# A change to a kernel

A Trainium2 kernel in Tile for eight cores. Each change is traced through the code before it is run; then its result is given, and at the end why.

## The inputs

From the reference program:

~~~python
D_MODEL = 1024
BATCH = 1
SEQ = 256
DEPTH = 2
CHUNK = 64
N_EVEN = (DEPTH + 1) // 2
N_ODD = DEPTH // 2
EPS = 1e-6
ADA_SCALE = 0.5
MIX_WIDTH = D_MODEL
POOL_WIDTH = MIX_WIDTH // 2
POOL_WINDOWS = (2, 4, 8, 16)
N_POOL = len(POOL_WINDOWS)
POOL_GROUP = POOL_WIDTH // N_POOL
S5_WIDTH = MIX_WIDTH - POOL_WIDTH
S5_GROUP = 16
S5_GROUPS = S5_WIDTH // S5_GROUP
S5_STATE = 64
S5_DT_MIN = 1e-3
S5_DT_MAX = 1e-1
M2_INNER = 2 * D_MODEL
M2_HEADDIM = 64
M2_HEADS = M2_INNER // M2_HEADDIM
M2_GROUPS = 8
M2_HPG = M2_HEADS // M2_GROUPS
M2_STATE = 128
M2_CONV = 4
M2_BC = M2_GROUPS * M2_STATE
M2_CONV_DIM = M2_INNER + 2 * M2_BC
M2_PROJ = M2_INNER + M2_CONV_DIM + M2_HEADS
M2_DT_MIN = 1e-3
M2_DT_MAX = 1e-1
FFN_HIDDEN = 2816
N_EXPERTS = 8
TOP_K = 2
EXPERT_HIDDEN = 3584
kernel_name = "hybrid_pool_s5_ssd_moe_streaming_trunk"
~~~

## The kernel

This version passes the check below. Parts that the changes do not touch are left out, as marked.

~~~python
import contextlib
import math
import ml_dtypes
import numpy as np
import concourse.bass as bass
from concourse import mybir
from concourse.kernels.custom_comms.mesh import (
    tile_mesh_allgather_device,
    tile_mesh_alltoall_device,
)
F32 = mybir.dt.float32
BF16 = mybir.dt.bfloat16
I32 = mybir.dt.int32
U32 = mybir.dt.uint32
AF = mybir.ActivationFunctionType
OP = mybir.AluOpType
AX = mybir.AxisListType
PSUM = bass.MemoryType.PSUM
RG = [list(range(8))]
P = 128
T = 256
D = 1024
ND = 8
EPS = 1e-6
CAP = 128
MAGIC = 12582912.0
def input_shard_spec():
    A = ("core_a", "core_b", "hbm")
# ... lines 29 to 68 left out
    cf = np.zeros((4, 4 + 512 + 2 + P), np.float32)
# ... lines 70 to 84 left out
    return ca.astype(bf), cb.astype(bf), cf, band.astype(bf), inv, np.arange(8, dtype=np.float32).reshape(8, 1)
def kernel(tc, ins, outs):
# ... lines 87 to 89 left out
    V, S, G, PE, Q = nc.vector, nc.scalar, nc.gpsimd, nc.tensor, nc.sync
# ... lines 91 to 98 left out
    with (
        tc.tile_pool(name="const", bufs=1) as cp,
        tc.tile_pool(name="slots", bufs=17) as sp,
        tc.tile_pool(name="big", bufs=4) as bp,
        tc.tile_pool(name="psum", bufs=8, space=PSUM) as pp,
        contextlib.ExitStack() as stack,
        contextlib.ExitStack() as stack_m,
    ):
        uid = [0]
        def nm(s):
            uid[0] += 1
            return f"{s}_{uid[0]}"
        def ps(shape, dt=F32):
            n = nm("ps")
            return pp.tile(shape, dt, name=n, tag="ps")
        def slot(shape, dt=BF16):
            n = nm("slot")
            return sp.tile(shape, dt, name=n, tag="slot")
        def big(shape, dt=BF16):
            n = nm("big")
            return bp.tile(shape, dt, name=n, tag="big")
        cur = [None]
        def phase(name):
            stack.close()
            cur[0] = stack.enter_context(tc.tile_pool(name=name, bufs=1))
        def keep(shape, dt, name):
            return cp.tile(shape, dt, name=name, tag=name)
        def cst(shape, dt, name):
            return cur[0].tile(shape, dt, name=name, tag=name)
        def wk(shape, dt, tag, bufs=2):
            return cur[0].tile(shape, dt, name=nm(tag), tag=tag, bufs=bufs)
        def uk(shape, dt, tag, bufs=1):
            return cp.tile(shape, dt, name=nm(tag), tag=tag, bufs=bufs)
# ... lines 132 to 134 left out
        def evac(out, in_):
            evac_i[0] += 1
            if evac_i[0] % 2:
                return V.tensor_copy(out=out, in_=in_)
            act_last[0] = S.copy(out=out, in_=in_)
            return act_last[0]
        def in_order(inst, before):
            tc.add_manual_dep(
                inst.ins,
                before.ins.name,
                mybir.DependencyInfo(mybir.DependencyClass.NoSync, mybir.DependencyReason.DATA),
                reason="engine_order",
            )
        def table(func, before):
            t = S.preload_act_table(func)
            in_order(t, before)
            return t
        todo = []
        def later(nbytes, fn):
            todo.append((nbytes, fn))
        def gated(inst, gate):
            if gate is not None:
                tc.add_manual_dep(
                    inst.ins,
                    gate.ins.name,
                    mybir.DependencyInfo(mybir.DependencyClass.Sync, mybir.DependencyReason.DATA),
                    reason="load_gate",
                )
        def release(gate, budget):
            left = budget * 1e6
            while todo and left > 0:
                n, fn = todo.pop(0)
                left -= n
                gated(fn(), gate)
# ... lines 169 to 173 left out
        S.dma_start(out=ca[:], in_=ca_d[:, :])
        S.dma_start(out=lam[:, 0, :], in_=ins["s5_lam_re"][0].rearrange("(k g) p -> k (g p)", k=2))
        S.dma_start(out=lam[:, 1, :], in_=ins["s5_lam_im"][0].rearrange("(k g) p -> k (g p)", k=2))
# ... lines 177 to 188 left out
        G.dma_start(out=sb[:, 0], in_=ins["s5_b_re"][0].rearrange("(k g) p h -> (g p) k h", k=2))
        G.dma_start(out=sb[:, 1], in_=ins["s5_b_im"][0].rearrange("(k g) p h -> (g p) k h", k=2))
        sc = cst([64, 2, 64], BF16, "sc")
        G.dma_start(out=sc[:, 0], in_=ins["s5_c_re"][0].rearrange("g h p -> (g h) p"))
        G.dma_start(out=sc[:, 1], in_=ins["s5_c_im"][0].rearrange("g h p -> (g h) p"))
# ... lines 194 to 203 left out
        G.dma_start(out=r2[0:1, 0:64], in_=ins["s5_d"][:, :])
        G.dma_start(out=r2[0:1, 64:128], in_=ins["pool_scale"][:, :])
# ... lines 206 to 210 left out
        cf = keep([4, 646], F32, "cf")
# ... lines 212 to 257 left out
        ada_a1, ada_b1 = slot([P, 3072]), slot([P, 3072])
# ... lines 259 to 261 left out
        w_ma = slot([P, ND, 512])
# ... lines 263 to 265 left out
        w_mo = slot([P, 2, D])
        later(5e5, lambda: Q.dma_start(out=w_mo[:], in_=ins["m2_w_out"][0].rearrange("(k p) f -> p k f", p=P)))
        wg_v = ins["moe_w_gate"][0, 0].rearrange("(d p) c -> p d c", p=P)
        wu_v = ins["moe_w_up"][0, 0].rearrange("(d p) c -> p d c", p=P)
        wd_v = ins["moe_w_down"][0, 0].rearrange("(k p) f -> p k f", p=P)
        first_pass = {"g": [], "u": [], "d": []}
        def expert_loads(put, store):
            for q in range(7):
                for key, v in (("g", wg_v), ("u", wu_v)):
                    def go(hf, key=key, v=v, q=q):
                        if hf == 0:
                            store[key].append(slot([P, ND, 512]))
                        return Q.dma_start(out=store[key][q][:, hf * 4 : hf * 4 + 4, :], in_=v[:, hf * 4 : hf * 4 + 4, q * 512 : (q + 1) * 512])
                    put(5e5, lambda go=go: go(0))
                    put(5e5, lambda go=go: go(1))
            for q in range(7):
                def god(hf, q=q):
                    if hf == 0:
                        store["d"].append(slot([P, 4, D]))
                    return Q.dma_start(out=store["d"][q][:, hf * 2 : hf * 2 + 2, :], in_=wd_v[:, q * 4 + hf * 2 : q * 4 + hf * 2 + 2, :])
                put(5e5, lambda god=god: god(0))
                put(5e5, lambda god=god: god(1))
        expert_loads(later, first_pass)
        def rsqrt_steps(x_ap, shape, mul, tag, box):
            v = wk(shape, F32, tag + "_v")
            V.tensor_scalar(out=v[:], in0=x_ap, scalar1=mul, scalar2=EPS, op0=OP.mult, op1=OP.add)
            yield
            yi = wk(shape, I32, tag + "_i")
            V.tensor_scalar(out=yi[:], in0=v[:].bitcast(I32), scalar1=1, scalar2=None, op0=OP.logical_shift_right)
            yield
            y = wk(shape, F32, tag + "_y", bufs=4)
            V.tensor_scalar(out=y[:].bitcast(I32), in0=yi[:], scalar1=-1.0, scalar2=float(0x5F3759DF), op0=OP.mult, op1=OP.add)
            yield
            for _ in range(2):
# ... lines 300 to 302 left out
                t2 = wk(shape, F32, tag + "_t2")
                V.scalar_tensor_tensor(out=t2[:], in0=t[:], scalar=-0.5, in1=v[:], op0=OP.mult, op1=OP.mult)
                yield
                y2 = wk(shape, F32, tag + "_y", bufs=4)
                V.scalar_tensor_tensor(out=y2[:], in0=t2[:], scalar=1.5, in1=y[:], op0=OP.add, op1=OP.mult)
                yield
                y = y2
            box.append(y)
        def warm(n):
            o = ps([P, 512])
            for _ in range(n):
                PE.matmul(o[:, 0:384], lhsT=ident, rhs=ca[:, 0:384], start=True, stop=True)
        def transpose(out, in_, idn):
            PE.transpose(out, in_, idn)
        mod = [keep([P, 48], F32, f"mod{l}") for l in range(2)]
        gain = [keep([P, 4, 8], F32, f"gain{l}") for l in range(2)]
        gates = []
        def mod_mul(blocks):
            mp = ps([P, 512])
            for j, w in enumerate(blocks):
                PE.matmul(mp[:, j : j + 1], lhsT=w, rhs=cT[:], start=True, stop=True)
            return mp
        def mod_send(tag, mp, n):
            mine = keep([P, n], F32, "mm" + tag)
            g = V.tensor_copy(out=mine[:], in_=mp[:, 0:n])
            every = keep([P, 8, n], F32, "me" + tag)
            gates.append(g)
            tile_mesh_allgather_device(tc, every[:], mine[:], "R p f -> S p R f", replica_groups=RG)
            return every
        def blocks_of(t, n):
            return [t[:, j * 128 : (j + 1) * 128] for j in range(n)]
        def mod_recv(every, l, lo, n):
            m = mod[l][:, lo : lo + n]
            V.tensor_reduce(out=m, in_=every[:].rearrange("p r f -> p f r"), op=OP.add, axis=AX.X)
            V.tensor_add(out=m, in0=m, in1=adab[:, l, lo : lo + n])
        def norm_scale(l, i):
            V.scalar_tensor_tensor(out=gain[l][:, 2 * i, :], in0=mod[l][:, 8 + 24 * i : 16 + 24 * i], scalar=1.0, in1=ng[:, l, 2 * i, :], op0=OP.add, op1=OP.mult)
        def branch_gate(l, i):
            V.tensor_mul(out=gain[l][:, 2 * i + 1, :], in0=mod[l][:, 16 + 24 * i : 24 + 24 * i], in1=ng[:, l, 2 * i + 1, :])
        manual = tc.manual_schedule(engines={mybir.EngineType.DVE, mybir.EngineType.Activation, mybir.EngineType.PE, mybir.EngineType.Pool})
        stack_m.enter_context(manual)
        MUL, ADD, SUB = OP.mult, OP.add, OP.subtract
        TWO_PI = 6.283185
        cps = ps([P, 512])
        PE.matmul(cps[:, 0:1], lhsT=c_row[:], rhs=ones[0:1, 0:1], start=True, stop=True)
        lp_ = ps([P, 512], BF16)
        for i in range(2):
            transpose(lp_[:, 2 * i : 2 * i + 2], lam[:, i, :], ident[0:2, 0:2])
        cT = keep([P, 1], BF16, "cT")
        cth = keep([P, 2], F32, "cth")
        S.activation(cth[:, 0:1], cps[:, 0:1], AF.Tanh, scale=0.5)
        V.tensor_scalar(out=cth[:, 1:2], in0=cth[:, 0:1], scalar1=0.5, scalar2=0.5, op0=MUL, op1=ADD)
        V.tensor_mul(out=cT[:], in0=cth[:, 1:2], in1=cps[:, 0:1])
        mpa = mod_mul(blocks_of(ada_a, 16))
        sq = cst([P, 16, 2], F32, "sq")
        stp, lr, li, t0, t1, t2, phi, mag, aph, cs_, sn, den, fr, fi, e0, e1 = (sq[:, i, :] for i in range(16))
        S.activation(stp, lst[:], AF.Exp)
        ss = cst([P, 2], F32, "ss")
        xn = big([P, 2, D])
        S.activation(xn[:, 0, :], x_tok[:, 0, :], AF.Square, accum_out=ss[:, 0:1])
        V.tensor_scalar(out=lr, in0=lp_[:, 0:2], scalar1=-1e-4, scalar2=None, op0=OP.min)
        V.tensor_copy(out=li, in_=lp_[:, 2:4])
        V.scalar_tensor_tensor(out=xn[:, 1, :], in0=x_tok[:, 1, :], scalar=1.0, in1=x_tok[:, 1, :], op0=MUL, op1=MUL, accum_out=ss[:, 1:2])
        mine_a = keep([P, 16], F32, "mma")
        V.tensor_copy(out=mine_a[:], in_=mpa[:, 0:16])
        tabs = slot([P, 3, 512], F32)
        ang, rnd, aab = (tabs[:, i, :] for i in range(3))
        trig = slot([P, 2, 512])
        cosT, sinT = trig[:, 0, :], trig[:, 1, :]
        ev_a = keep([P, 8, 16], F32, "mea")
        tile_mesh_allgather_device(tc, ev_a[:], mine_a[:], "R p f -> S p R f", replica_groups=RG)
        for fn in soon_:
            fn()
        def interleave(*gens):
            live = list(gens)
            while live:
                for g in list(live):
                    try:
                        next(g)
                    except StopIteration:
                        live.remove(g)
        def newton(box):
            yield from rsqrt_steps(ss[:], [P, 2], 1.0 / D, "rs0", box)
# ... lines 386 to 403 left out
        box = []
        interleave(newton(box), phases())
        rs0 = box[0]
        S.activation(mag, t0, AF.Exp)
        S.activation(sn, phi, AF.Sin, scale=TWO_PI)
        S.activation(cs_, aph, AF.Sin, scale=-TWO_PI, bias=epsc[:, 1:2])
        for i in range(2):
            gt = V.tensor_scalar(out=xn[:, i, :], in0=x_tok[:, i, :], scalar1=rs0[:, i : i + 1], scalar2=None, op0=MUL)
            if i == 0:
                release(gt, 3.3)
        pt = ps([P, 512], BF16)
        transpose(pt[:, 0:64], r1[:], ident[0:64, 0:64])
        transpose(pt[:, 64:160], r1b[:], ident[0:96, 0:96])
        transpose(pt[:, 160:164], r2[:], ident[0:4, 0:4])
        par = keep([P, 164], F32, "par")
        V.tensor_copy(out=par[:], in_=pt[:, 0:164])
        ng = par[:, 0:64].rearrange("p (l i d) -> p l i d", l=2, i=4)
        adab = par[:, 64:160].rearrange("p (l c) -> p l c", l=2)
        s5d = par[0:64, 160:161]
        psc = par[64:128, 160:161]
        hpzs = []
        for q in range(2):
            hpz = ps([P, 4, T], BF16)
            for dd in range(4):
                for i in range(2):
                    d = 4 * q + dd
                    transpose(hpz[:, dd, i * 128 : (i + 1) * 128], xn[:, i, d * 128 : (d + 1) * 128], ident)
            hpzs.append(hpz)
        bb = cst([P, 6, 2, 16], F32, "bb")
        bbd = cst([P, 4, 64], BF16, "bbd")
        cbd = cst([64, 2, 2, P], BF16, "cbd")
        def bk(ap):
            return ap.unsqueeze(2).to_broadcast([P, 2, 16])
        def table_steps():
            for k in range(2):
                V.tensor_scalar(out=ang[:, k * T : (k + 1) * T], in0=trow, scalar1=phi[:, k : k + 1], scalar2=None, op0=MUL)
                yield
            V.tensor_scalar(out=rnd, in0=ang, scalar1=MAGIC, scalar2=MAGIC, op0=ADD, op1=SUB)
            yield
            V.tensor_sub(out=ang, in0=ang, in1=rnd)
            S.activation(sinT, ang, AF.Sin, scale=TWO_PI)
            yield
            V.scalar_tensor_tensor(out=aab, in0=ang, scalar=-1.0, in1=ang, op0=MUL, op1=OP.max)
            S.activation(cosT, aab, AF.Sin, scale=-TWO_PI, bias=epsc[:, 1:2])
            yield
        def factor_steps():
# ... lines 450 to 475 left out
            for ri in range(2):
                for k in range(2):
                    V.tensor_tensor(
                        out=bbd[:, 2 * ri + k, :].rearrange("p (g h) -> p g h", g=4),
                        in0=bb[:, 4 + ri, k, :].unsqueeze(1).to_broadcast([P, 4, 16]),
                        in1=bmask[:, k, :].unsqueeze(2).to_broadcast([P, 4, 16]),
                        op=MUL,
                    )
            yield
        h0T = big([P, ND, T])
        def h0_steps():
            mod_recv(ev_a, 0, 0, 16)
            yield
            norm_scale(0, 0)
            yield
            for q in range(2):
                for dd in range(4):
                    d = 4 * q + dd
                    if q:
                        S.activation(h0T[:, d, :], hpzs[q][:, dd, :], AF.Identity, bias=m0[:, d : d + 1], scale=g0[:, 0, d : d + 1])
                    else:
                        V.tensor_scalar(out=h0T[:, d, :], in0=hpzs[q][:, dd, :], scalar1=g0[:, 0, d : d + 1], scalar2=m0[:, d : d + 1], op0=MUL, op1=ADD)
                        yield
        m0, g0 = mod[0], gain[0]
        tb_, fs_, hs_ = table_steps(), factor_steps(), h0_steps()
        for _ in range(2):
# ... lines 502 to 507 left out
        for i in range(2):
            for k in range(2):
                V.tensor_tensor(
                    out=cbd[:, i, k, :].rearrange("c (g p) -> c g p", g=2),
                    in0=sc[:, i, :].unsqueeze(1).to_broadcast([64, 2, 64]),
                    in1=cmask[:, k, :].unsqueeze(2).to_broadcast([64, 2, 64]),
                    op=MUL,
                )
# ... lines 516 to 524 left out
        V.tensor_copy(out=bT[:].rearrange("p a b -> p (a b)"), in_=btp[:])
        u5b = cst([64, T], BF16, "u5b")
        V.tensor_copy(out=u5b[:], in_=up[:, 0:T])
        u5s = cst([64, T], F32, "u5s")
        S.copy(out=u5s[:], in_=up[:, 0:T])
        bu = slot([P, 2, 512])
        for ri in range(2):
            b_ = ps([P, 512])
            for k in range(2):
                PE.matmul(b_[:, k * T : (k + 1) * T], lhsT=bT[:, 2 * ri + k, :], rhs=u5b[:], start=True, stop=True)
            (S.copy if ri else V.tensor_copy)(out=bu[:, ri, :], in_=b_[:])
        utp = ps([P, 512])
        for i in range(2):
            for d in range(ND):
                PE.matmul(utp[:, i * 128 : (i + 1) * 128], lhsT=h0T[:, d, i * 128 : (i + 1) * 128], rhs=w_in[:, d, 64:192], start=d == 0, stop=d == ND - 1)
        ut = cst([P, 2, P], BF16, "ut")
        act_last[0] = S.copy(out=ut[:].rearrange("p i c -> p (i c)"), in_=utp[:, 0:256])
        table(AF.Gelu_apprx_tanh, act_last[0])
        pop = ps([P, 512])
# ... lines 544 to 551 left out
        def scan(z, w):
            for k in range(2):
                V.tensor_tensor_scan(
                    out=z[:, k * T : (k + 1) * T],
                    data0=mag[:, k : k + 1].to_broadcast([P, T]),
                    data1=w[:, k * T : (k + 1) * T],
                    initial=0.0,
                    op0=MUL,
                    op1=ADD,
                )
        V.tensor_mul(out=a0, in0=bur, in1=cosT)
        V.tensor_mul(out=a3, in0=bur, in1=sinT)
        V.tensor_mul(out=a1, in0=bui, in1=sinT)
        V.tensor_mul(out=a2, in0=bui, in1=cosT)
        V.tensor_add(out=wr, in0=a0, in1=a1)
        V.tensor_sub(out=wi_, in0=a2, in1=a3)
        scan(zr, wr)
        ctp = ps([P, 4, 64], BF16)
        for i in range(2):
            for k in range(2):
                transpose(ctp[:, 2 * i + k, :], cbd[:, i, k, :], ident[0:64, 0:64])
        cTm = cst([P, 6, 64], BF16, "cTm")
        S.copy(out=cTm[:, 0:2, :], in_=ctp[:, 0:2, :])
        S.activation(cTm[:, 2:4, :], ctp[:, 0:2, :], AF.Copy, scale=-1.0)
        S.activation(cTm[:, 4:6, :], ctp[:, 2:4, :], AF.Copy, scale=-1.0)
        mpb = mod_mul(blocks_of(ada_b0, 32))
        V.tensor_mul(out=pr[:, 0, :], in0=zr, in1=cosT)
        V.tensor_mul(out=pr[:, 2, :], in0=zr, in1=sinT)
        scan(zi, wi_)
        ev_b = mod_send("b", mpb, 32)
        V.tensor_mul(out=pr[:, 1, :], in0=zi, in1=sinT)
        V.tensor_mul(out=pr[:, 3, :], in0=zi, in1=cosT)
        warm(8)
        yp = ps([P, 512])
        n = 0
        for i, wsel in ((0, 0), (2, 2), (1, 1), (3, 2)):
            for k in range(2):
                PE.matmul(yp[0:64, 0:T], lhsT=cTm[:, 2 * wsel + k, :], rhs=pr[:, i, k * T : (k + 1) * T], start=n == 0, stop=n == 7)
                n += 1
        ypre = cst([64, T], F32, "ypre")
        V.scalar_tensor_tensor(out=ypre[:], in0=u5s[:], scalar=s5d, in1=yp[0:64, 0:T], op0=MUL, op1=ADD)
        yg = cst([64, T], BF16, "yg")
        gt = S.activation(yg[:], ypre[:], AF.Gelu_apprx_tanh)
        release(gt, 1.2)
        yga = cst([64, 8, T], BF16, "yga")
        tile_mesh_allgather_device(tc, yga[:], yg[:], "R p f -> S p R f", replica_groups=RG)
        pooled = cst([P, T], BF16, "pooled")
        V.tensor_mul(out=pooled[:], in0=pop[:, 0:T], in1=invc[:])
        ymix = cst([P, T], BF16, "ymix")
        ypp = ps([P, 512])
        PE.matmul(ypp[64:128, 0:T], lhsT=pool_w[:], rhs=pooled[:], start=True, stop=True)
        S.activation(ymix[64:128, :], ypp[64:128, 0:T], AF.Copy, scale=psc)
        warm(12)
        gl = ps([P, 512])
        for r in range(8):
            PE.matmul(gl[0:64, 0:T], lhsT=w_glu[:, r, :], rhs=yga[:, r, :], start=r == 0, stop=r == 7)
        sg = cst([64, T], F32, "sg")
        S.activation(sg[:], gl[0:64, 0:T], AF.Tanh, scale=0.5)
        V.tensor_scalar(out=sg[:], in0=sg[:], scalar1=0.5, scalar2=0.5, op0=MUL, op1=ADD)
        V.tensor_mul(out=ymix[0:64, :], in0=sg[:], in1=yg[:])
        def down(rs_in, pairs, between=None):
            last = None
            for d0 in range(0, ND, 2):
                o = ps([P, 512])
                for dd in range(2):
                    d = d0 + dd
                    for k, (w, a) in enumerate(pairs):
                        PE.matmul(o[:, dd * T : (dd + 1) * T], lhsT=w[:, d * 128 : (d + 1) * 128], rhs=a, start=k == 0, stop=k == len(pairs) - 1)
                if d0 == 2 and between is not None:
                    between()
                last = evac(
                    rs_in[:, :, d0 * 32 : d0 * 32 + 64].rearrange("p s (d t) -> p d s t", d=2),
                    o[:].rearrange("p (d s t) -> p d s t", d=2, s=8),
                )
            return last
        rs_in = big([P, 8, 256])
        gt = down(rs_in, [(w_out, ymix[:])])
        release(gt, 1.2)
        xT = keep([P, ND, 32], F32, "xT")
        xp = ps([P, 512], BF16)
        for d in range(ND):
            transpose(xp[:, d * 32 : (d + 1) * 32], x_own[:, d * 128 : (d + 1) * 128], ident[0:32, 0:32])
        V.tensor_copy(out=xT[:].rearrange("p d t -> p (d t)"), in_=xp[:, 0:256])
        def flat(ap):
            return ap.rearrange("p d t -> p (d t)")
        def bc_t(ap):
            return ap.unsqueeze(1).to_broadcast([P, ND, 32])
        def bc_d(ap):
            return ap.unsqueeze(2).to_broadcast([P, ND, 32])
        def exchange_reduce(rs_in, extra=False, nwarm=10):
            f = 288 if extra else 256
            rs_out = big([P, 8, f])
            tile_mesh_alltoall_device(tc, rs_out[:], rs_in[:], replica_groups=RG)
            table(AF.Sqrt, act_last[0])
            warm(nwarm)
            acc = ps([P, ND, 32])
            for r in range(8):
                PE.matmul(flat(acc[:]), lhsT=ident, rhs=rs_out[:, r, 0:256], start=r == 0, stop=r == 7)
            return acc, rs_out
        def sumsq(src):
            sqt = uk([P, ND, 32], BF16, "sqt")
            S.activation(sqt[:], src, AF.Square)
            o = ps([P, 512])
            for d in range(ND):
                PE.matmul(o[:, 0:32], lhsT=ones, rhs=sqt[:, d, :], start=d == 0, stop=d == ND - 1)
            return o[:, 0:32]
        def inv_rms(sm, n, tag):
            s = uk([P, 32], F32, tag + "s")
            act_last[0] = S.activation(s[:], sm, AF.Sqrt, scale=1.0 / n, bias=epsc[:, 0:1])
            r = uk([P, 32], F32, tag + "r")
            V.reciprocal(out=r[:], in_=s[:])
            return r
        def add_branch(acc, gain, pre=None):
            sm = sumsq(acc[:])
            ga = uk([P, ND, 32], F32, "ga")
            V.tensor_tensor(out=ga[:], in0=acc[:], in1=bc_d(gain), op=OP.mult)
            if pre is not None:
                sv = uk([P, 32], F32, "sv")
                V.tensor_mul(out=sv[:], in0=sm, in1=pre[:])
                V.tensor_mul(out=sv[:], in0=sv[:], in1=pre[:])
                sm = sv[:]
            r = inv_rms(sm, D, "ra")
            if pre is not None:
                r2_ = uk([P, 32], F32, "r2_")
                V.tensor_mul(out=r2_[:], in0=r[:], in1=pre[:])
                r = r2_
            t = uk([P, ND, 32], F32, "tb")
            V.tensor_tensor(out=t[:], in0=ga[:], in1=bc_t(r[:]), op=OP.mult)
            V.tensor_add(out=flat(xT[:]), in0=flat(xT[:]), in1=flat(t[:]))
        def modulated(gain, shift, budget, func, nwarm=14):
            sm = sumsq(xT[:])
            xg = uk([P, ND, 32], F32, "xg")
            V.tensor_tensor(out=xg[:], in0=xT[:], in1=bc_d(gain), op=OP.mult)
            r = inv_rms(sm, D, "rm")
            table(func, act_last[0])
            t = uk([P, ND, 32], F32, "tc")
            V.tensor_tensor(out=t[:], in0=xg[:], in1=bc_t(r[:]), op=OP.mult)
            h = uk([P, ND, 32], BF16, "hown", bufs=2)
            gt = V.tensor_tensor(out=h[:], in0=t[:], in1=bc_d(shift), op=OP.add)
            release(gt, budget)
            ha = big([P, 8, 256])
            tile_mesh_allgather_device(tc, ha[:], flat(h[:]), "R p f -> S p R f", replica_groups=RG)
            warm(nwarm)
            return ha
        acc, _ = exchange_reduce(rs_in)
        mod_recv(ev_b, 0, 16, 32)
        branch_gate(0, 0)
        norm_scale(0, 1)
        branch_gate(0, 1)
        add_branch(acc, g0[:, 1, :])
        ha = modulated(g0[:, 2, :], m0[:, 24:32], 3.2, AF.Silu, nwarm=0)
        ev_c = mod_send("c", mod_mul(blocks_of(ada_a1, 24) + blocks_of(ada_b1, 24)), 48)
        warm(8)
        hpf = keep([4, 4], F32, "hpf")
        V.tensor_copy(out=hpf[:, 0:3], in_=hp[:])
        S.activation(hpf[:, 3:4], hpf[:, 1:2], AF.Exp)
        drh = keep([4, 2], F32, "drh")
        V.tensor_scalar(out=drh[:], in0=cf[0:4, 516:518], scalar1=hpf[:, 2:3], scalar2=None, op0=OP.mult)
        cvp = ps([P, 4, 8], BF16)
        for b in range(4):
            transpose(cvp[:, b, 0:5], cvr[:, b * 128 : (b + 1) * 128], ident[0:5, 0:5])
        cv = keep([P, 4, 5], F32, "cv")
        V.tensor_copy(out=cv[:], in_=cvp[:, :, 0:5])
        mnp = ps([P, 512], BF16)
        transpose(mnp[:, 0:2], m2n[:], ident[0:2, 0:2])
        m2ng = keep([P, 2], F32, "m2ng")
        V.tensor_copy(out=m2ng[:], in_=mnp[:, 0:2])
        dps = ps([P, 512])
        PE.matmul(dps[:, 0:2], lhsT=cf[0:4, 518:646], rhs=drh[:], start=True, stop=True)
        dcol = keep([P, 2], F32, "dcol")
        V.tensor_copy(out=dcol[:], in_=dps[:, 0:2])
        cdg = slot([P, 16, P])
        for k in range(4):
            for b in range(4):
                V.tensor_scalar(out=cdg[:, 4 * k + b, :], in0=ident, scalar1=cv[:, b, k : k + 1], scalar2=None, op0=OP.mult)
        phase("ph1")
        def hd(ha, d):
            return ha[:, :, d * 32 : (d + 1) * 32]
        act = cst([P, 3, T], BF16, "ffn_act")
        for b, w in ((0, 128), (1, 128), (2, 96)):
            gp, upz = ps([P, 512]), ps([P, 512])
            for o, wt in ((gp, w_fg), (upz, w_fu)):
                for d in range(ND):
                    PE.matmul(o[0:w, 0:T], lhsT=wt[:, d, b * 128 : b * 128 + w], rhs=hd(ha, d), start=d == 0, stop=d == ND - 1)
            gs = wk([P, T], F32, "gs")
            S.activation(gs[0:w, :], gp[0:w, 0:T], AF.Silu)
            V.tensor_mul(out=act[0:w, b, :], in0=gs[0:w, :], in1=upz[0:w, 0:T])
        rs_in = big([P, 8, 256])
        gt = down(rs_in, [(w_fd[:, 0, :], act[:, 0, :]), (w_fd[:, 1, :], act[:, 1, :]), (w_fd[0:96, 2, :], act[0:96, 2, :])])
        release(gt, 1.2)
        mod_recv(ev_c, 1, 0, 48)
        for i in range(2):
            norm_scale(1, i)
            branch_gate(1, i)
        acc, _ = exchange_reduce(rs_in)
        add_branch(acc, g0[:, 3, :])
        m1, g1 = mod[1], gain[1]
        ha = modulated(g1[:, 0, :], m1[:, 0:8], 5.0, AF.Softplus)
        phase("ph2")
        asel = cst([4, 516], F32, "asel")
        V.tensor_scalar(out=asel[:], in0=cf[0:4, 0:516], scalar1=hpf[:, 3:4], scalar2=-1.0, op0=OP.mult, op1=OP.mult)
        xbc = cst([P, 4, 3 + T], BF16, "xbc")
        V.memset(xbc[:, :, 0:3], 0.0)
        def proj(o, wt, lo, n):
            for d in range(ND):
                PE.matmul(o, lhsT=wt[:, d, lo : lo + n], rhs=hd(ha, d), start=d == 0, stop=d == ND - 1)
        onesf = ones_row(cst, V)
        dtp = ps([4, 512])
        proj(dtp[:, 0:T], w_mb, 256, 4)
        dtr = cst([4, 2, T], F32, "dtr")
        dtv, csv = (dtr[:, i, :] for i in range(2))
        table(AF.Exp, S.activation(dtv, dtp[:, 0:T], AF.Softplus, bias=hpf[:, 0:1]))
        V.tensor_tensor_scan(out=csv, data0=onesf[:], data1=dtv, initial=0.0, op0=OP.mult, op1=OP.add)
        bcp = ps([P, 2, T])
        for b in range(2):
            proj(bcp[:, b, :], w_mb, b * 128, 128)
        V.tensor_copy(out=xbc[:, 2:4, 3 : 3 + T], in_=bcp[:])
        tkp = ps([P, 512])
        for i in range(2):
            tsl = slice(i * 128, (i + 1) * 128)
            PE.matmul(tkp[:, 8 + 4 * i : 12 + 4 * i], lhsT=csv[:, tsl], rhs=asel[:, 0:4], start=True, stop=True)
            transpose(tkp[:, 4 * i : 4 * i + 4], dtv[:, tsl], identf[0:4, 0:4])
        tok = cst([P, 2, 2, 4], F32, "tok")
        tokf = tok[:].rearrange("p a b c -> p (a b c)")
        V.tensor_copy(out=tokf, in_=tkp[:, 0:16])
        csb = [ps([P, 512]) for _ in range(2)]
        for j in range(4):
            PE.matmul(csb[j // 2][:, (j % 2) * T : (j % 2 + 1) * T], lhsT=asel[:, 4 + 128 * j : 132 + 128 * j], rhs=csv, start=True, stop=True)
        xsp = ps([P, 2, T])
        for b in range(2):
            proj(xsp[:, b, :], w_ma, 256 + b * 128, 128)
        dec = cst([P, 4, 384], BF16, "dec")
        last = None
        for j in range(4):
            src = csb[j // 2][:, (j % 2) * T : (j % 2 + 1) * T]
            seg = wk([P, 384], F32, "seg")
            V.tensor_scalar(out=seg[:, 0:256], in0=src, scalar1=tok[:, 1, 0, j : j + 1], scalar2=0.0, op0=OP.subtract, op1=OP.min)
            V.tensor_scalar(out=seg[:, 256:384], in0=src[:, 128:256], scalar1=tok[:, 1, 1, j : j + 1], scalar2=0.0, op0=OP.subtract, op1=OP.min)
            last = S.activation(dec[:, j, :], seg[:], AF.Exp)
        V.tensor_copy(out=xbc[:, 0:2, 3 : 3 + T], in_=xsp[:])
        table(AF.Silu, last)
        xc = cst([P, 4, T], BF16, "xc")
# ... lines 794 to 800 left out
        zp = ps([P, 2, T])
        proj(zp[:, 0, :], w_ma, 0, 128)
        cbp = ps([P, 512])
        PE.matmul(cbp[:, 0:256], lhsT=xc[:, 2, 0:128], rhs=xc[:, 3, :], start=True, stop=True)
        PE.matmul(cbp[:, 256:384], lhsT=xc[:, 2, 128:256], rhs=xc[:, 3, 128:256], start=True, stop=True)
        proj(zp[:, 1, :], w_ma, 128, 128)
        cbm = cst([P, 384], BF16, "cbm")
        V.tensor_mul(out=cbm[:, 0:128], in0=cbp[:, 0:128], in1=causal)
        V.tensor_copy(out=cbm[:, 128:256], in_=cbp[:, 128:256])
        V.tensor_mul(out=cbm[:, 256:384], in0=cbp[:, 256:384], in1=causal)
# ... lines 811 to 817 left out
        def mixing(j):
            mm = wk([P, 384], BF16, "mm", bufs=4)
            V.tensor_mul(out=mm[:], in0=dec[:, j, :], in1=cbm[:])
            mms.append(mm)
        xst = cst([P, 2, 4, 64], BF16, "xst")
        for i in range(2):
            mixing(i)
            V.tensor_tensor(
                out=xst[:, i],
                in0=xtp[:, i, :].rearrange("p (j c) -> p j c", j=4),
                in1=tok[:, 0, i, :].unsqueeze(2).to_broadcast([P, 4, 64]),
                op=OP.mult,
            )
        ytp = [ps([P, 512]) for _ in range(2)]
        for j in range(4):
            if j >= 2:
                mixing(j)
            mm = mms[j]
            o = ytp[j // 2][(j % 2) * 64 : (j % 2 + 1) * 64, 0:T]
            PE.matmul(o, lhsT=xst[:, 0, j, :], rhs=mm[:, 0:256], start=True, stop=False)
            PE.matmul(o[:, 128:256], lhsT=xst[:, 1, j, :], rhs=mm[:, 256:384], start=False, stop=True)
        zsg = cst([P, 2, T], F32, "zsg")
        for b in range(2):
            S.activation(zsg[:, b, :], zs[:, b, :], AF.Copy, scale=m2ng[:, b : b + 1])
        gy = cst([P, 2, T], BF16, "gy")
        sq2 = cst([P, 2, T], F32, "sq2")
        ybs = []
        for b in range(2):
            yb = wk([P, T], F32, "yb")
            V.scalar_tensor_tensor(out=yb[:], in0=xc[:, b, :], scalar=dcol[:, b : b + 1], in1=ytp[b][:, 0:T], op0=OP.mult, op1=OP.add)
            V.tensor_mul(out=gy[:, b, :], in0=yb[:], in1=zsg[:, b, :])
            ybs.append(yb)
        for b in range(2):
            V.tensor_mul(out=sq2[:, b, :], in0=ybs[b][:], in1=zs[:, b, :])
        S.activation(sq2[:], sq2[:], AF.Square)
        rs_in = big([P, 8, 288])
        def sq_sum():
            V.tensor_add(out=rs_in[:, :, 256:288], in0=sq2[:, 0, :].rearrange("p (s t) -> p s t", s=8), in1=sq2[:, 1, :].rearrange("p (s t) -> p s t", s=8))
        gt = down(rs_in, [(w_mo[:, 0, :], gy[:, 0, :]), (w_mo[:, 1, :], gy[:, 1, :])], sq_sum)
        release(gt, 1.2)
        acc, rs_out = exchange_reduce(rs_in, extra=True)
        ssp = ps([P, 512])
        for r in range(8):
            PE.matmul(ssp[:, 0:32], lhsT=ones, rhs=rs_out[:, r, 256:288], start=r == 0, stop=r == 7)
        rm = inv_rms(ssp[:, 0:32], 2048, "rq")
        add_branch(acc, g1[:, 1, :], pre=rm)
        ha = modulated(g1[:, 2, :], m1[:, 24:32], 100.0, AF.Silu)
        phase("ph3")
        gu = [ps([P, 4, P]) for _ in range(4)]
        for t in gu:
            V.memset(t[:], 0.0)
        hc = big([P, ND, T])
        for lo, hi, cp_ in ((0, 3, V.tensor_copy), (5, 8, S.copy), (3, 5, V.tensor_copy)):
            cp_(
                out=hc[:, lo:hi, :].rearrange("p d (r t) -> p d r t", r=8),
                in_=ha[:].rearrange("p r (d t) -> p d r t", d=ND)[:, lo:hi],
            )
        def tokens(d, i):
            return hc[:, d, i * 128 : (i + 1) * 128]
# ... lines 877 to 881 left out
        for i in range(2):
            hq = ps([P, D], BF16)
            for d in range(ND):
                transpose(hq[:, d * 128 : (d + 1) * 128], tokens(d, i), ident)
            hqs.append(hq)
        lg = cst([P, 2, 8], F32, "lg")
        V.tensor_tensor(out=lg[:], in0=lp[:], in1=b_r[:].unsqueeze(1).to_broadcast([P, 2, 8]), op=OP.add)
        tv = cst([P, 2, 8], F32, "tv")
        ti = cst([P, 2, 8], U32, "ti")
# ... lines 891 to 893 left out
        V.tensor_copy(out=tf[:], in_=ti[:, :, 0:2])
        mk = cst([P, 2, 2], F32, "mk")
        V.tensor_scalar(out=mk[:], in0=tf[:], scalar1=eid[:, 0:1], scalar2=None, op0=OP.is_equal)
        sel = cst([P, 2], BF16, "sel")
        V.tensor_add(out=sel[:], in0=mk[:, :, 0], in1=mk[:, :, 1])
        self_ = cst([P, 2], F32, "self_")
        V.tensor_add(out=self_[:], in0=mk[:, :, 0], in1=mk[:, :, 1])
        df = cst([P, 2], F32, "df")
        V.tensor_sub(out=df[:], in0=tv[:, :, 0], in1=tv[:, :, 1])
        th = cst([P, 2], F32, "th")
        ht = big([P, 2, D])
        S.copy(out=ht[:, 0, :], in_=hqs[0][:])
        S.activation(th[:], df[:], AF.Tanh, scale=0.5)
        S.copy(out=ht[:, 1, :], in_=hqs[1][:])
        selp = ps([P, 512])
        PE.matmul(selp[:, 0:1], lhsT=ustrict, rhs=sel[:, 0:1], start=True, stop=True)
        PE.matmul(selp[:, 1:2], lhsT=ones, rhs=sel[:, 0:1], start=True, stop=False)
        PE.matmul(selp[:, 1:2], lhsT=ustrict, rhs=sel[:, 1:2], start=False, stop=True)
        PE.matmul(selp[:, 2:3], lhsT=ones, rhs=sel[:, 0:1], start=True, stop=False)
        PE.matmul(selp[:, 2:3], lhsT=ones, rhs=sel[:, 1:2], start=False, stop=True)
        pos = cst([P, 3], F32, "pos")
        V.tensor_copy(out=pos[:], in_=selp[:, 0:3])
# ... lines 916 to 918 left out
        V.tensor_copy(out=cnt[:, 0:1], in_=pos[0:1, 2:3])
        V.tensor_scalar(out=cnt[:, 1:2], in0=pos[0:1, 2:3], scalar1=1.0, scalar2=float(CAP), op0=OP.max, op1=OP.min)
        def gate_steps():
            V.tensor_scalar(out=w2[:, :, 0], in0=th[:], scalar1=0.5, scalar2=0.5, op0=OP.mult, op1=OP.add)
            V.tensor_scalar(out=w2[:, :, 1], in0=th[:], scalar1=-0.5, scalar2=0.5, op0=OP.mult, op1=OP.add)
            V.tensor_mul(out=w2[:], in0=w2[:], in1=mk[:])
            V.tensor_add(out=gate[:], in0=w2[:, :, 0], in1=w2[:, :, 1])
        rs_in = big([P, 8, 256])
        def expert_pass(first, width):
            if first == 0:
                wts = first_pass
            else:
                wts = {"g": [], "u": [], "d": []}
                expert_loads(lambda n, fn: fn(), wts)
            w_g, w_u, w_d = wts["g"], wts["u"], wts["d"]
            pm = cst([P, 2, P], BF16, f"pm{first}")
            pg = cst([P, 2, P], BF16, f"pg{first}")
            po = cst([P, 2], F32, f"po{first}")
            V.tensor_scalar(out=po[:], in0=pos[:, 0:2], scalar1=float(-first), scalar2=None, op0=OP.add)
            for i in range(2):
                V.tensor_scalar(out=pm[:, i, :], in0=iota, scalar1=po[:, i : i + 1], scalar2=self_[:, i : i + 1], op0=OP.is_equal, op1=OP.mult)
            if first == 0:
                gate_steps()
            for i in range(2):
                V.tensor_scalar(out=pg[:, i, :], in0=pm[:, i, :], scalar1=gate[:, i : i + 1], scalar2=None, op0=OP.mult)
            hs = cst([P, ND, P], BF16, f"hs{first}")
            for q in range(2):
                o = ps([P, 4, P])
                for dd in range(4):
                    d = 4 * q + dd
                    for i in range(2):
                        PE.matmul(o[:, dd, :], lhsT=ht[:, i, d * 128 : (d + 1) * 128], rhs=pm[:, i, :], start=i == 0, stop=i == 1)
                evac(hs[:, 4 * q : 4 * q + 4, :], o[:])
            ptp = ps([P, T], BF16)
            for i in range(2):
                transpose(ptp[:, i * 128 : (i + 1) * 128], pg[:, i, :], ident)
            pT = cst([P, T], BF16, f"pT{first}")
            evac(pT[:], ptp[:])
            ac = cst([P, 28, P], BF16, "moe_act")
            for q in range(7):
                gp, up_ = gu[2 * (q % 2)], gu[2 * (q % 2) + 1]
                for o, wt in ((gp, w_g[q]), (up_, w_u[q])):
                    for b in range(4):
                        for d in range(ND):
                            oo, hh = o[:, b, :], hs[:, d, :]
                            if width is not None:
                                oo, hh = oo.shape_from_register(width), hh.shape_from_register(width)
                            PE.matmul(oo, lhsT=wt[:, d, b * 128 : (b + 1) * 128], rhs=hh, start=d == 0, stop=d == ND - 1)
                gs = wk([P, 4, P], F32, "mgs")
                S.activation(gs[:], gp[:], AF.Silu)
                V.tensor_mul(out=ac[:, 4 * q : 4 * q + 4, :], in0=gs[:], in1=up_[:])
            yo = [ps([P, 512]) for _ in range(2)]
            for k in range(28):
                for hf in range(2):
                    PE.matmul(yo[hf][:], lhsT=ac[:, k, :], rhs=w_d[k // 4][:, k % 4, hf * 512 : (hf + 1) * 512], start=k == 0, stop=k == 27)
            ys = cst([P, D], BF16, f"ys{first}")
            for hf in range(2):
                evac(ys[:, hf * 512 : (hf + 1) * 512], yo[hf][:])
            return ys, pT
# ... lines 978 to 980 left out
        width = PE.shape_register(0)
        with tc.manual_schedule(engines={mybir.EngineType.PE}):
            PE.move_shape([width], [((1, n_w),)])
            ys, pT = expert_pass(0, width)
        down(rs_in, [(ys, pT[:])])
        warm(8)
        with tc.If(n_e > CAP):
            ys2, pT2 = expert_pass(CAP, None)
            down(rs_in, [(ys, pT[:]), (ys2, pT2[:])])
        acc, _ = exchange_reduce(rs_in, nwarm=0)
        add_branch(acc, g1[:, 3, :])
        xb = uk([P, ND, 32], BF16, "hown", bufs=2)
        V.tensor_copy(out=flat(xb[:]), in_=flat(xT[:]))
        op_ = ps([P, 256], BF16)
        for d in range(ND):
            q = d // 2
            transpose(op_[32 * q : 32 * q + 32, (d % 2) * 128 : (d % 2 + 1) * 128], xb[:, d, :], ident)
        of = cst([P, 256], BF16, "of")
        V.tensor_copy(out=of[:], in_=op_[:])
        oa = big([P, 8, 256])
        tile_mesh_allgather_device(tc, oa[:], of[:], "R p f -> S p R f", replica_groups=RG)
        ov = outs[0][0].rearrange("(r t) f -> t r f", r=8)
        for q in range(4):
            (Q, S)[q % 2].dma_start(out=ov[:, :, q * 256 : (q + 1) * 256], in_=oa[32 * q : 32 * q + 32, :, :])
def ones_row(cst, V):
    t = cst([4, T], F32, "ones_row")
    V.memset(t[:], 1.0)
    return t
~~~

## The check

Each version is built for the chip and then run in the instruction-level simulator with its race detector on. The run must end, and the outputs must be finite and agree with the reference within bounds. A version can fail by a data race, a semaphore race, a deadlock, NaN or inf, wrong values, a read of memory that it has not written, or a refusal by the build. The simulator fills memory that was never written with NaN and refuses most reads of bytes that still belong to an earlier tile. Tile gives a tile its slot at its first write; tiles of one tag take their slots in the order in which the code first writes them, while other ready work may be reordered; a deadlock over slots is found when the kernel is built.

## Change 1, to the kernel above

~~~diff
--- before.py
+++ after.py
@@ -316,24 +316,28 @@
             PE.transpose(out, in_, idn)
         mod = [keep([P, 48], F32, f"mod{l}") for l in range(2)]
         gain = [keep([P, 4, 8], F32, f"gain{l}") for l in range(2)]
-        gates = []
         def mod_mul(blocks):
             mp = ps([P, 512])
             for j, w in enumerate(blocks):
                 PE.matmul(mp[:, j : j + 1], lhsT=w, rhs=cT[:], start=True, stop=True)
             return mp
-        def mod_send(tag, mp, n):
-            mine = keep([P, n], F32, "mm" + tag)
-            g = V.tensor_copy(out=mine[:], in_=mp[:, 0:n])
-            every = keep([P, 8, n], F32, "me" + tag)
-            gates.append(g)
-            tile_mesh_allgather_device(tc, every[:], mine[:], "R p f -> S p R f", replica_groups=RG)
-            return every
+        def mod_attach(rs_in, mine, n):
+            parts = keep([P, 2, n], BF16, f"mp{n}")
+            G.tensor_copy(out=parts[:, 0, :], in_=mine)
+            G.tensor_tensor(out=parts[:, 1, :], in0=mine, in1=parts[:, 0, :], op=OP.subtract)
+            G.tensor_copy(
+                out=rs_in[:, :, 256 : 256 + 2 * n],
+                in_=parts[:].rearrange("p i f -> p (i f)").unsqueeze(1).to_broadcast([P, 8, 2 * n]),
+            )
+        def mod_sum(rs_out, l, lo, n):
+            m = mod[l][:, lo : lo + n]
+            V.tensor_reduce(out=m, in_=rs_out[:, :, 256 : 256 + 2 * n].rearrange("p r (i f) -> p f r i", i=2), op=OP.add, axis=AX.XY)
+            V.tensor_add(out=m, in0=m, in1=adab[:, l, lo : lo + n])
         def blocks_of(t, n):
             return [t[:, j * 128 : (j + 1) * 128] for j in range(n)]
         def mod_recv(every, l, lo, n):
             m = mod[l][:, lo : lo + n]
-            V.tensor_reduce(out=m, in_=every[:].rearrange("p r f -> p f r"), op=OP.add, axis=AX.X)
+            V.tensor_reduce(out=m, in_=every.rearrange("p r f -> p f r"), op=OP.add, axis=AX.X)
             V.tensor_add(out=m, in0=m, in1=adab[:, l, lo : lo + n])
         def norm_scale(l, i):
             V.scalar_tensor_tensor(out=gain[l][:, 2 * i, :], in0=mod[l][:, 8 + 24 * i : 16 + 24 * i], scalar=1.0, in1=ng[:, l, 2 * i, :], op0=OP.add, op1=OP.mult)
@@ -410,7 +414,7 @@
         for i in range(2):
             gt = V.tensor_scalar(out=xn[:, i, :], in0=x_tok[:, i, :], scalar1=rs0[:, i : i + 1], scalar2=None, op0=MUL)
             if i == 0:
-                release(gt, 3.3)
+                release(gt, 5.0)
         pt = ps([P, 512], BF16)
         transpose(pt[:, 0:64], r1[:], ident[0:64, 0:64])
         transpose(pt[:, 64:160], r1b[:], ident[0:96, 0:96])
@@ -484,7 +488,7 @@
             yield
         h0T = big([P, ND, T])
         def h0_steps():
-            mod_recv(ev_a, 0, 0, 16)
+            mod_recv(ev_a[:], 0, 0, 16)
             yield
             norm_scale(0, 0)
             yield
@@ -574,14 +578,16 @@
         S.copy(out=cTm[:, 0:2, :], in_=ctp[:, 0:2, :])
         S.activation(cTm[:, 2:4, :], ctp[:, 0:2, :], AF.Copy, scale=-1.0)
         S.activation(cTm[:, 4:6, :], ctp[:, 2:4, :], AF.Copy, scale=-1.0)
+        rs_in = big([P, 8, 320])
         mpb = mod_mul(blocks_of(ada_b0, 32))
         V.tensor_mul(out=pr[:, 0, :], in0=zr, in1=cosT)
         V.tensor_mul(out=pr[:, 2, :], in0=zr, in1=sinT)
         scan(zi, wi_)
-        ev_b = mod_send("b", mpb, 32)
+        mine_b = keep([P, 32], F32, "mmb")
+        S.copy(out=mine_b[:], in_=mpb[:, 0:32])
         V.tensor_mul(out=pr[:, 1, :], in0=zi, in1=sinT)
         V.tensor_mul(out=pr[:, 3, :], in0=zi, in1=cosT)
-        warm(8)
+        warm(3)
         yp = ps([P, 512])
         n = 0
         for i, wsel in ((0, 0), (2, 2), (1, 1), (3, 2)):
@@ -592,9 +598,10 @@
         V.scalar_tensor_tensor(out=ypre[:], in0=u5s[:], scalar=s5d, in1=yp[0:64, 0:T], op0=MUL, op1=ADD)
         yg = cst([64, T], BF16, "yg")
         gt = S.activation(yg[:], ypre[:], AF.Gelu_apprx_tanh)
-        release(gt, 1.2)
+        release(gt, 2.2)
         yga = cst([64, 8, T], BF16, "yga")
         tile_mesh_allgather_device(tc, yga[:], yg[:], "R p f -> S p R f", replica_groups=RG)
+        mod_attach(rs_in, mine_b[:], 32)
         pooled = cst([P, T], BF16, "pooled")
         V.tensor_mul(out=pooled[:], in0=pop[:, 0:T], in1=invc[:])
         ymix = cst([P, T], BF16, "ymix")
@@ -624,9 +631,8 @@
                     o[:].rearrange("p (d s t) -> p d s t", d=2, s=8),
                 )
             return last
-        rs_in = big([P, 8, 256])
         gt = down(rs_in, [(w_out, ymix[:])])
-        release(gt, 1.2)
+        release(gt, 2.2)
         xT = keep([P, ND, 32], F32, "xT")
         xp = ps([P, 512], BF16)
         for d in range(ND):
@@ -638,12 +644,11 @@
             return ap.unsqueeze(1).to_broadcast([P, ND, 32])
         def bc_d(ap):
             return ap.unsqueeze(2).to_broadcast([P, ND, 32])
-        def exchange_reduce(rs_in, extra=False, nwarm=10):
-            f = 288 if extra else 256
-            rs_out = big([P, 8, f])
+        def exchange_reduce(rs_in, extra=0, waiting=lambda: warm(10)):
+            rs_out = big([P, 8, 256 + extra])
             tile_mesh_alltoall_device(tc, rs_out[:], rs_in[:], replica_groups=RG)
             table(AF.Sqrt, act_last[0])
-            warm(nwarm)
+            waiting()
             acc = ps([P, ND, 32])
             for r in range(8):
                 PE.matmul(flat(acc[:]), lhsT=ident, rhs=rs_out[:, r, 0:256], start=r == 0, stop=r == 7)
@@ -693,15 +698,24 @@
             tile_mesh_allgather_device(tc, ha[:], flat(h[:]), "R p f -> S p R f", replica_groups=RG)
             warm(nwarm)
             return ha
-        acc, _ = exchange_reduce(rs_in)
-        mod_recv(ev_b, 0, 16, 32)
+        mine_c = keep([P, 48], F32, "mmc")
+        def mod_c(i):
+            mp = mod_mul(blocks_of((ada_a1, ada_b1)[i], 24))
+            V.tensor_copy(out=mine_c[:, 24 * i : 24 * i + 24], in_=mp[:, 0:24])
+        def wait_c():
+            mod_c(0)
+            warm(4)
+        acc, rs_out = exchange_reduce(rs_in, extra=64, waiting=wait_c)
+        mod_sum(rs_out, 0, 16, 32)
         branch_gate(0, 0)
         norm_scale(0, 1)
         branch_gate(0, 1)
         add_branch(acc, g0[:, 1, :])
         ha = modulated(g0[:, 2, :], m0[:, 24:32], 3.2, AF.Silu, nwarm=0)
-        ev_c = mod_send("c", mod_mul(blocks_of(ada_a1, 24) + blocks_of(ada_b1, 24)), 48)
-        warm(8)
+        mod_c(1)
+        warm(6)
+        rs_in = big([P, 8, 352])
+        mod_attach(rs_in, mine_c[:], 48)
         hpf = keep([4, 4], F32, "hpf")
         V.tensor_copy(out=hpf[:, 0:3], in_=hp[:])
         S.activation(hpf[:, 3:4], hpf[:, 1:2], AF.Exp)
@@ -724,6 +738,14 @@
         for k in range(4):
             for b in range(4):
                 V.tensor_scalar(out=cdg[:, 4 * k + b, :], in0=ident, scalar1=cv[:, b, k : k + 1], scalar2=None, op0=OP.mult)
+        na = keep([4, 1], F32, "na")
+        V.tensor_scalar(out=na[:], in0=hpf[:, 3:4], scalar1=-1.0, scalar2=None, op0=OP.mult)
+        sel3 = keep([68, 516], BF16, "sel3")
+        cs3 = keep([68, T], BF16, "cs3")
+        G.memset(sel3[:], 0.0)
+        G.memset(cs3[:], 0.0)
+        for i in range(3):
+            G.tensor_copy(out=sel3[32 * i : 32 * i + 4, :], in_=cf[0:4, 0:516])
         phase("ph1")
         def hd(ha, d):
             return ha[:, :, d * 32 : (d + 1) * 32]
@@ -736,20 +758,17 @@
             gs = wk([P, T], F32, "gs")
             S.activation(gs[0:w, :], gp[0:w, 0:T], AF.Silu)
             V.tensor_mul(out=act[0:w, b, :], in0=gs[0:w, :], in1=upz[0:w, 0:T])
-        rs_in = big([P, 8, 256])
         gt = down(rs_in, [(w_fd[:, 0, :], act[:, 0, :]), (w_fd[:, 1, :], act[:, 1, :]), (w_fd[0:96, 2, :], act[0:96, 2, :])])
-        release(gt, 1.2)
-        mod_recv(ev_c, 1, 0, 48)
-        for i in range(2):
+        release(gt, 1.6)
+        acc, rs_out = exchange_reduce(rs_in, extra=96)
+        mod_sum(rs_out, 1, 0, 48)
+        for i in range(2):
+            branch_gate(1, i)
             norm_scale(1, i)
-            branch_gate(1, i)
-        acc, _ = exchange_reduce(rs_in)
         add_branch(acc, g0[:, 3, :])
         m1, g1 = mod[1], gain[1]
         ha = modulated(g1[:, 0, :], m1[:, 0:8], 5.0, AF.Softplus)
         phase("ph2")
-        asel = cst([4, 516], F32, "asel")
-        V.tensor_scalar(out=asel[:], in0=cf[0:4, 0:516], scalar1=hpf[:, 3:4], scalar2=-1.0, op0=OP.mult, op1=OP.mult)
         xbc = cst([P, 4, 3 + T], BF16, "xbc")
         V.memset(xbc[:, :, 0:3], 0.0)
         def proj(o, wt, lo, n):
@@ -762,24 +781,31 @@
         dtv, csv = (dtr[:, i, :] for i in range(2))
         table(AF.Exp, S.activation(dtv, dtp[:, 0:T], AF.Softplus, bias=hpf[:, 0:1]))
         V.tensor_tensor_scan(out=csv, data0=onesf[:], data1=dtv, initial=0.0, op0=OP.mult, op1=OP.add)
+        V.tensor_scalar(out=cs3[0:4, :], in0=csv, scalar1=na[:, 0:1], scalar2=None, op0=OP.mult)
+        rem = cst([4, T], F32, "rem")
+        V.scalar_tensor_tensor(out=rem[:], in0=csv, scalar=na[:, 0:1], in1=cs3[0:4, :], op0=OP.mult, op1=OP.subtract)
+        mid = cst([4, T], BF16, "mid")
+        V.tensor_copy(out=mid[:], in_=rem[:])
+        S.copy(out=cs3[32:36, :], in_=rem[:])
+        V.tensor_sub(out=cs3[64:68, :], in0=rem[:], in1=mid[:])
         bcp = ps([P, 2, T])
         for b in range(2):
             proj(bcp[:, b, :], w_mb, b * 128, 128)
         V.tensor_copy(out=xbc[:, 2:4, 3 : 3 + T], in_=bcp[:])
+        xsp = ps([P, 2, T])
+        for b in range(2):
+            proj(xsp[:, b, :], w_ma, 256 + b * 128, 128)
         tkp = ps([P, 512])
         for i in range(2):
             tsl = slice(i * 128, (i + 1) * 128)
-            PE.matmul(tkp[:, 8 + 4 * i : 12 + 4 * i], lhsT=csv[:, tsl], rhs=asel[:, 0:4], start=True, stop=True)
+            PE.matmul(tkp[:, 8 + 4 * i : 12 + 4 * i], lhsT=cs3[:, tsl], rhs=sel3[:, 0:4], start=True, stop=True)
             transpose(tkp[:, 4 * i : 4 * i + 4], dtv[:, tsl], identf[0:4, 0:4])
         tok = cst([P, 2, 2, 4], F32, "tok")
         tokf = tok[:].rearrange("p a b c -> p (a b c)")
         V.tensor_copy(out=tokf, in_=tkp[:, 0:16])
         csb = [ps([P, 512]) for _ in range(2)]
         for j in range(4):
-            PE.matmul(csb[j // 2][:, (j % 2) * T : (j % 2 + 1) * T], lhsT=asel[:, 4 + 128 * j : 132 + 128 * j], rhs=csv, start=True, stop=True)
-        xsp = ps([P, 2, T])
-        for b in range(2):
-            proj(xsp[:, b, :], w_ma, 256 + b * 128, 128)
+            PE.matmul(csb[j // 2][:, (j % 2) * T : (j % 2 + 1) * T], lhsT=sel3[:, 4 + 128 * j : 132 + 128 * j], rhs=cs3[:], start=True, stop=True)
         dec = cst([P, 4, 384], BF16, "dec")
         last = None
         for j in range(4):
@@ -828,6 +854,7 @@
                 in1=tok[:, 0, i, :].unsqueeze(2).to_broadcast([P, 4, 64]),
                 op=OP.mult,
             )
+        warm(3)
         ytp = [ps([P, 512]) for _ in range(2)]
         for j in range(4):
             if j >= 2:
@@ -836,6 +863,7 @@
             o = ytp[j // 2][(j % 2) * 64 : (j % 2 + 1) * 64, 0:T]
             PE.matmul(o, lhsT=xst[:, 0, j, :], rhs=mm[:, 0:256], start=True, stop=False)
             PE.matmul(o[:, 128:256], lhsT=xst[:, 1, j, :], rhs=mm[:, 256:384], start=False, stop=True)
+        warm(4)
         zsg = cst([P, 2, T], F32, "zsg")
         for b in range(2):
             S.activation(zsg[:, b, :], zs[:, b, :], AF.Copy, scale=m2ng[:, b : b + 1])
@@ -854,8 +882,8 @@
         def sq_sum():
             V.tensor_add(out=rs_in[:, :, 256:288], in0=sq2[:, 0, :].rearrange("p (s t) -> p s t", s=8), in1=sq2[:, 1, :].rearrange("p (s t) -> p s t", s=8))
         gt = down(rs_in, [(w_mo[:, 0, :], gy[:, 0, :]), (w_mo[:, 1, :], gy[:, 1, :])], sq_sum)
-        release(gt, 1.2)
-        acc, rs_out = exchange_reduce(rs_in, extra=True)
+        release(gt, 1.6)
+        acc, rs_out = exchange_reduce(rs_in, extra=32)
         ssp = ps([P, 512])
         for r in range(8):
             PE.matmul(ssp[:, 0:32], lhsT=ones, rhs=rs_out[:, r, 256:288], start=r == 0, stop=r == 7)
@@ -987,7 +1015,7 @@
         with tc.If(n_e > CAP):
             ys2, pT2 = expert_pass(CAP, None)
             down(rs_in, [(ys, pT[:]), (ys2, pT2[:])])
-        acc, _ = exchange_reduce(rs_in, nwarm=0)
+        acc, _ = exchange_reduce(rs_in, waiting=lambda: None)
         add_branch(acc, g1[:, 3, :])
         xb = uk([P, ND, 32], BF16, "hown", bufs=2)
         V.tensor_copy(out=flat(xb[:]), in_=flat(xT[:]))
~~~

### Trace

1. Hunks in order.
   - `gates` and `mod_send` go. `mod_attach` (Pool; tags `mp32`, `mp48`) and `mod_sum` (DVE) come. `mod_recv` takes an access pattern.
   - Load budgets: 3.3→5.0, 1.2→2.2, 1.2→2.2, 1.2→1.6, 1.2→1.6 (tag `slot`, 17 slots).
   - `rs_in` becomes `big([P, 8, 320])`, made early. `mine_b` is written by `S.copy`. `warm(8)` becomes `warm(3)`.
   - `exchange_reduce` takes `extra` as a width and a `waiting` callback.
   - `mine_c` is filled in two halves by `mod_c`. The second `rs_in` is [P, 8, 352].
   - `na`, `sel3` [68, 516] and `cs3` [68, 256] arrive in the const pool; `asel` goes; `rem` and `mid` join ph2.
   - The `xsp` projection moves ahead of `tkp`; new `warm(3)` and `warm(4)`.
   - The last exchange waits on nothing extra.

2. Leftover callers. `mod_send` had two printed uses, "b" and "c", both replaced. `mod_recv` keeps one, `mod_recv(ev_a[:], 0, 0, 16)`, whose body now uses `every.rearrange` on an access pattern. All three `exchange_reduce` calls besides the first use `extra=96`, `extra=32` or `waiting=lambda: None`. No printed line reads `gates`, `asel`, `ev_b` or `ev_c`.

3. `mod_attach` with n = 32. `parts` is [P, 2, 32] BF16. Half 0 is bf16(mine), half 1 is bf16(mine − half 0). The broadcast copy sends 64 values to each of 8 rows, columns 256:320, matching the tile width 320. For n = 48 the columns are 256:352 of 352. Can Pool take these operands? The Trainium skill's PSUM page bars Pool only from PSUM; `mine_b`, `mine_c`, `parts` and `rs_in` are all SBUF, and PSUM is read by `S.copy` and `V.tensor_copy`. Successive Pool instructions touch equal partitions, and Tile tracks the dependence.

4. Does every rank's part reach every rank? Row s of `rs_in` goes to rank s, and all eight rows carry the same 2n values, so `rs_out[:, r, 256:]` holds rank r's parts. `mod_sum` views "p r (i f) -> p f r i" and reduces XY: 8 × 2 values per f, giving [P, n] in F32. For n = 32 it fills `mod[0][:, 16:48]`; for n = 48 `mod[1][:, 0:48]`. High plus low keeps about 16 bits, far finer than the BF16 activations. Before the exchange, the evacuations fill columns 0:256 (`d0 * 32` to `d0 * 32 + 64`, d0 = 0, 2, 4, 6) and Pool fills the rest. All 320 or 352 columns are written.

5. Consumers of the modulation. `branch_gate(0, 0)`, `norm_scale(0, 1)` and `branch_gate(0, 1)` follow `mod_sum(rs_out, 0, 16, 32)`. For layer 1 the loop follows `mod_sum(rs_out, 1, 0, 48)`; the swapped pair writes different gain rows (2i+1 and 2i), so the order is harmless. `add_branch(acc, g0[:, 3, :])` needs only layer 0, already complete.

6. `mine_c`. `mod_c(0)` writes columns 0:24 from `ada_a1`, `mod_c(1)` writes 24:48 from `ada_b1`, the same block order as the former concatenation. `mod_attach(rs_in, mine_c[:], 48)` comes after both. Is `ada_a1` loaded in trace order before `mod_c(0)`? The old read came after 3.3 + 1.2 + 1.2 + 3.2 = 8.9 MB released; the new one after 5.0 + 2.2 + 2.2 = 9.4 MB. Its queue entry is among left-out lines, but the tile is made before `w_ma` and ahead of the expert entries. The budget covers the earlier read.

7. Could larger budgets deadlock the 17 slots? Non-expert later loads can be estimated at 6 to 7 MB in about 8 tiles. By `cdg`, 12.6 MB is released, so roughly 12 half loads, 6 or 7 expert tiles. Live then: 8 + 7 + `cdg` = 16. Phase-0 tiles (`tabs`, `trig`, `bu`) are all read before this point. The next 1.6 and 5.0 bring about 13 expert tiles; with the FFN weights finished, `w_ma`, `w_mb`, `w_mo` and `cdg` add 4, giving 17. Later expert tiles wait for slots whose readers stand earlier in the trace than their own readers. The count is estimated because some slot creations are left out, yet no printed cycle appears.

8. Tag `big`, 4 slots. First `rs_in` gets its slot at the Pool write after `yg`, with `xn` and `h0T` already read out by their transposes and projections. Then `rs_out`, `ha`, second `rs_in` (before the FFN), second `rs_out`: at most `ha`, `rs_in`, `rs_out` are live with one remainder. No later tile is needed to free an earlier one.

9. Pool order. `mod_attach` stands after the `yga` gather in the trace and depends on `mine_b`, an Activation write placed earlier. The exchange follows it. `sel3` and `cs3` work depends only on `cf`. None waits on a later Pool instruction.

10. Three-way split. `cs3[0:4]` = bf16(csv·na). `rem` = csv·na − `cs3[0:4]` in F32. `mid` and `cs3[32:36]` are both the BF16 rounding of `rem`, on DVE and Activation; `cs3[64:68]` = rem − mid. The sum keeps about 24 bits. Would the selector lose bits in BF16? `asel` was `cf` times −exp(A) per row; now `na` carries −exp(A) and `cf[0:4, 0:516]` alone is cast. Its values lie in left-out table lines; its role, first 4 columns giving per-head columns and four 128-wide blocks giving per-head broadcasts, fits a 0/1 selector.

11. Rows 4:32 and 36:64 of both operands come from `G.memset` to 0, so the K = 68 contraction reads no unwritten byte and no NaN × 0. Start partitions are 0, 32 and 64. Both SBUF inputs of the `scalar_tensor_tensor` and of the `tensor_sub` start at partition 0, one quadrant, so the hang rule of the Trainium skill's VectorE page does not apply. The Pool copy moves rows 0:4 to 32:36 and 64:68; the skill does not forbid differing start partitions between input and output, and the memset before it is a tracked write.

12. `tkp`: start=True matmuls and fp32 transposes share a bank. As the PSUM page says, `first_mm` clears bits, not data, and each region is a single-instruction group. Columns 0:16 are all written.

13. PSUM slots, 8. With `xsp` moved: `dtp`, `bcp`, `xsp`, `tkp`, two `csb` make 6, and `dtp` and `bcp` have readers earlier than `csb`. `warm(3)` before `ytp` adds one tile without a reader, beside `xtp`, `cbp` and two `ytp`. The tile in `mod_c` is read at once. All fit.

14. Space in the const pool and `big`: big slots grow from 4608 to 5632 bytes, +4096 over four. `sel3` 1032, `cs3` 512 and `parts` 320 come; `meb` 1024 and `mec` 1536 go. Net growth is about 3.4 KiB; ph2 loses `asel` (2064) for `rem` and `mid` (1536). The total cannot be formed.

15. Weighing. The riskiest new access is the K = 68 read of `cs3`, closed by `G.memset(cs3[:], 0.0)`. The next risk is the slot budget, estimated as fitting. No certain fault was found; the forecast is a pass, with slot deadlock or space as residual doubts.

Verdict before the run: it passes the check (chance of passing: 80 in 100).

### Result

The version passed the check.

## Why change 1 passed

A near version produced NaN or inf:

~~~text
concourse.bass_interp.WorkerFailure: Worker process crashed during simulation: 2 (exit code 1)
Worker 2 raised bass_rust.NonfiniteError: big_42_438 has 20 nan elements, 0.048828125%
~~~

From that version to this one:

~~~diff
--- before.py
+++ after.py
@@ -323,9 +323,15 @@
             return mp
         def mod_attach(rs_in, mine, n):
-            f = rs_in[:].rearrange("p s f -> p (s f)").bitcast(F32).rearrange("p (s f) -> p s f", s=8)
-            G.tensor_copy(out=f[:, :, 128 : 128 + n], in_=mine.unsqueeze(1).to_broadcast([P, 8, n]))
-        def mod_view(rs_out, n):
-            f = rs_out[:].rearrange("p s f -> p (s f)").bitcast(F32).rearrange("p (s f) -> p s f", s=8)
-            return f[:, :, 128 : 128 + n]
+            parts = keep([P, 2, n], BF16, f"mp{n}")
+            G.tensor_copy(out=parts[:, 0, :], in_=mine)
+            G.tensor_tensor(out=parts[:, 1, :], in0=mine, in1=parts[:, 0, :], op=OP.subtract)
+            G.tensor_copy(
+                out=rs_in[:, :, 256 : 256 + 2 * n],
+                in_=parts[:].rearrange("p i f -> p (i f)").unsqueeze(1).to_broadcast([P, 8, 2 * n]),
+            )
+        def mod_sum(rs_out, l, lo, n):
+            m = mod[l][:, lo : lo + n]
+            V.tensor_reduce(out=m, in_=rs_out[:, :, 256 : 256 + 2 * n].rearrange("p r (i f) -> p f r i", i=2), op=OP.add, axis=AX.XY)
+            V.tensor_add(out=m, in0=m, in1=adab[:, l, lo : lo + n])
         def blocks_of(t, n):
             return [t[:, j * 128 : (j + 1) * 128] for j in range(n)]
@@ -701,5 +707,5 @@
             warm(4)
         acc, rs_out = exchange_reduce(rs_in, extra=64, waiting=wait_c)
-        mod_recv(mod_view(rs_out, 32), 0, 16, 32)
+        mod_sum(rs_out, 0, 16, 32)
         branch_gate(0, 0)
         norm_scale(0, 1)
@@ -756,5 +762,5 @@
         release(gt, 1.6)
         acc, rs_out = exchange_reduce(rs_in, extra=96)
-        mod_recv(mod_view(rs_out, 48), 1, 0, 48)
+        mod_sum(rs_out, 1, 0, 48)
         for i in range(2):
             branch_gate(1, i)
~~~

The riskiest place is how fp32 partial sums travel inside the BF16 tiles `rs_in` and `rs_out`. `mod_attach` writes genuine BF16 numbers: `parts[:, 0, :]` is the rounded value and `parts[:, 1, :]` the rounded remainder. `mod_sum` adds both halves over all 8 ranks with `axis=AX.XY`. Every exchanged element is therefore finite under the tile's own dtype.

The near version bitcast the tile to F32 and copied the raw word into columns 256 onward. Viewed as BF16, an fp32 word's low half is arbitrary mantissa bits and can have an all-ones exponent. The message counts 20 NaN elements as 0.048828125%, so 40960 elements were checked, which is 128 × 320. That is one [P, 320] row of the first exchange, likely as it moved. It holds 128 × 32 = 4096 low halves; about 1 in 256, some 16, should look like NaN, close to 20.

The deciding rule is the simulator's: it checks the source that such an exchange reads, in the dtype of the view through which it is read, and the exchange is given `rs_in[:]` with no bitcast, so as BF16. `acc` reads only `rs_out[:, r, 0:256]` and the near version read its words back as F32, so those bits never entered arithmetic as BF16. A byte-exact copy should be harmless on the chip (not run).

The trace in hindsight. One small slip is found: the sizes of step 14 add up to 4096 + 1032 + 512 + 320 − 1024 − 1536 = 3400 bytes, which is about 3.3 KiB and not 3.4. Steps 3 and 4 decided it: `parts` holds BF16 halves, all 320 or 352 columns are written, and 8 × 2 values are summed per column. They never asked what an fp32 word would look like in a BF16 tile, the fault the near version met, and step 15 named the K = 68 read of `cs3` as the riskiest access instead. Steps 6 and 7 rested on left-out loads and an estimated slot count, step 10 on unseen table values, and step 14 formed no space total. The pass settles slots and space for the build, and the 0/1 selector guess as far as the output bounds reach.

To carry over. When fp32 values are packed into a BF16 tile for an exchange, check whether each 16-bit element is finite as BF16, because this simulator judges the data by the dtype of the view through which it is read, and an exchange given the tile without a bitcast reads it as BF16; splitting into a rounded value and a remainder keeps them finite.
